# A change to a kernel

A Trainium2 kernel in Tile for eight cores. Each change is traced through the code before it is run; then its result is given, and at the end why.

## The inputs

From the reference program:

~~~python
D_MODEL = 1024
BATCH = 1
SEQ = 2048
DEPTH = 1
MEM_LEN = 256
CHUNK = 64
EPS = 1e-6
MLSTM_HEADS = 4
MLSTM_W = D_MODEL // 2
MLSTM_HD = MLSTM_W // MLSTM_HEADS
CONV_W = 4
F_BIAS_LO = 3.0
F_BIAS_HI = 6.0
GLA_HEADS = 4
GLA_WV = D_MODEL // 2
GLA_WK = GLA_WV // 2
GLA_DK = GLA_WK // GLA_HEADS
GLA_DV = GLA_WV // GLA_HEADS
GLA_RANK = 16
GLA_TAU = 16.0
XATTN_HEADS = 4
XATTN_HD = D_MODEL // XATTN_HEADS
D_FF = 4 * D_MODEL
IN_SPLITS = [MLSTM_W, MLSTM_W, MLSTM_W, MLSTM_W, MLSTM_HEADS, MLSTM_HEADS,
             GLA_WK, GLA_WK, GLA_WV, GLA_WV, GLA_RANK]
D_IN = sum(IN_SPLITS)
IN_SPLIT_IDX = [int(c) for c in np.cumsum(IN_SPLITS)[:-1]]
MIX_W = MLSTM_W + GLA_WV
kernel_name = 'hybrid_mlstm_gla_block'
_drawn_inputs = setup_float32
def setup_float32(seed: int = 0) -> dict:
    key = jax.random.key(0)
    ks = jax.random.split(key, 24)
    f32 = jnp.float32
    def nrm(k, shape, scale):
        return jax.random.normal(k, shape, f32) * scale
    def gain(k, shape):
        return 1.0 + 0.01 * jax.random.normal(k, shape, f32)
    f_bias = (jnp.linspace(F_BIAS_LO, F_BIAS_HI, MLSTM_HEADS, dtype=f32)[None]
              + nrm(ks[6], (DEPTH, MLSTM_HEADS), 0.01))
    return {
        'x': nrm(ks[0], (BATCH, SEQ, D_MODEL), 1.0),
        'mem': nrm(ks[1], (BATCH, MEM_LEN, D_MODEL), 1.0),
        'mix_norm_g': gain(ks[2], (DEPTH, D_MODEL)),
        'w_in': nrm(ks[3], (DEPTH, D_MODEL, D_IN), D_MODEL ** -0.5),
        'conv_w': nrm(ks[4], (DEPTH, CONV_W, 2 * MLSTM_W), CONV_W ** -0.5),
        'conv_b': nrm(ks[5], (DEPTH, 2 * MLSTM_W), 0.01),
        'mlstm_i_b': nrm(ks[7], (DEPTH, MLSTM_HEADS), 0.1),
        'mlstm_f_b': f_bias,
        'mlstm_norm_g': gain(ks[8], (DEPTH, MLSTM_W)),
        'gla_wa2': nrm(ks[9], (DEPTH, GLA_RANK, GLA_WK), GLA_RANK ** -0.5),
        'gla_ba': nrm(ks[10], (DEPTH, GLA_WK), 0.1),
        'gla_norm_g': gain(ks[11], (DEPTH, GLA_WV)),
        'w_out': nrm(ks[12], (DEPTH, MIX_W, D_MODEL), MIX_W ** -0.5),
        'xattn_norm_g': gain(ks[13], (DEPTH, D_MODEL)),
        'mem_norm_g': gain(ks[14], (DEPTH, D_MODEL)),
        'wq_x': nrm(ks[15], (DEPTH, D_MODEL, D_MODEL), D_MODEL ** -0.5),
        'wk_x': nrm(ks[16], (DEPTH, D_MODEL, D_MODEL), D_MODEL ** -0.5),
        'wv_x': nrm(ks[17], (DEPTH, D_MODEL, D_MODEL), D_MODEL ** -0.5),
        'wo_x': nrm(ks[18], (DEPTH, D_MODEL, D_MODEL), D_MODEL ** -0.5),
        'mlp_norm_g': gain(ks[19], (DEPTH, D_MODEL)),
        'w1': nrm(ks[20], (DEPTH, D_MODEL, D_FF), D_MODEL ** -0.5),
        'w2': nrm(ks[21], (DEPTH, D_FF, D_MODEL), D_FF ** -0.5),
        'final_norm_g': gain(ks[22], (D_MODEL,)),
    }
def setup_float32(seed=0):
    import zlib
    import numpy as np
    out = dict(_drawn_inputs(seed))
    spreads = {}
    factors = {'mix_norm_g': 5.368,
     'conv_b': 64.0,
     'mlstm_i_b': 64.0,
     'mlstm_norm_g': 200.0,
     'gla_ba': 3.067,
     'gla_norm_g': 35.018,
     'xattn_norm_g': 23.447,
     'mem_norm_g': 24.349,
     'mlp_norm_g': 177.225,
     'final_norm_g': 178.351}
    for name, (base, spread) in spreads.items():
        noise = np.random.default_rng([zlib.crc32(name.encode()), seed]).standard_normal(out[name].shape)
        drawn = base * np.exp(spread * noise) if base else spread * noise
        out[name] = __import__('jax').numpy.asarray(drawn.astype(out[name].dtype))
    for name, factor in factors.items():
        out[name] = (out[name] * factor).astype(out[name].dtype)
    return out
def setup_inputs():
    return {k: jnp.asarray(v).astype(jnp.bfloat16) for k, v in setup_float32(0).items()}
~~~

## The kernel

This version passes the check below. Parts that the changes do not touch are left out, as marked.

~~~python
import math
from concourse import mybir
import concourse.bass as bass
from concourse.libnrt import PhysicalAddress
from concourse.replica_groups import logical_to_physical_core_id
from concourse.kernels.custom_comms.operand import get_peer_info
A = mybir.AluOpType
AF = mybir.ActivationFunctionType
AX = mybir.AxisListType
BF = mybir.dt.bfloat16
F32 = mybir.dt.float32
H16 = mybir.dt.float16
LN16 = math.log(16.0)
EPS = 1e-6
NEG = -1.0e30
LNC = math.log(0.25 * 128 ** -0.5)
PE = mybir.EngineType.PE
PL = mybir.EngineType.Pool
CORE = ("core_a", "core_b", "hbm")
def input_shard_spec():
    return {
        "x": (None, CORE, None),
        "wk_x": (None, None, CORE),
        "wv_x": (None, None, CORE),
    }
def kernel(tc, ins, outs):
    nc = tc.nc
    out = outs[0]
    G = [list(range(8))]
# ... lines 30 to 33 left out
    with tc.sbuf_pool(name="cst", bufs=1) as cst, \
            tc.sbuf_pool(name="wp", bufs=1) as wp, \
            tc.psum_pool(name="ps", bufs=1) as ps:
        def mm_bank(name):
            return ps.tile([128, 512], F32, name=name, tag="mm", bufs=4)
        def tp_bank(name):
            return ps.tile([128, 8, 128], H16, name=name, tag="tp", bufs=2)
        def sm_bank(name):
            return ps.tile([128, 512], F32, name=name, tag="sm", bufs=2)
        mx_cm = tc.sbuf_pool(name="mix", bufs=1)
        mx_ = mx_cm.__enter__()
        wk = mx_
        DV, AC = mybir.EngineType.DVE, mybir.EngineType.Activation
        ms0 = tc.manual_schedule(engines={PE, PL, DV, AC})
        ms0.__enter__()
        xt = cst.tile([128, 2, 1024], BF, name="xt")
        for t in range(2):
            nc.sync.dma_start(out=xt[:, t, :], in_=x[t * 128:(t + 1) * 128, :])
        vec = cst.tile([50, 128], BF, name="vec")
        vec2 = cst.tile([32, 128], BF, name="vec2")
        voff = {}
        rows = [0, 0]
        def vload(which, key, ap, n):
            row = rows[which]
            (nc.sync, nc.gpsimd)[which].dma_start(out=(vec, vec2)[which][row:row + n, :], in_=ap)
            voff[key] = row + 50 * which
            rows[which] += n
# ... lines 61 to 64 left out
        W_ga = mx_.tile([128, 8, 16], BF, name="w_ga")
        W_if = mx_.tile([128, 8, 8], BF, name="w_if")
# ... lines 67 to 69 left out
        half = cst.tile([128, 16], F32, name="half")
        nc.vector.memset(half[:], -0.5)
        epsc = cst.tile([128, 1], F32, name="epsc")
        nc.vector.memset(epsc[:], EPS)
        ident = cst.tile([128, 128], BF, name="ident")
# ... lines 75 to 77 left out
        identh = cst.tile([128, 128], H16, name="identh")
        nc.vector.tensor_copy(identh[:], ident[:])
        ifb = mx_.tile([4, 2], BF, name="ifb")
        nc.gpsimd.dma_start(out=ifb[:, 0:1], in_=ins["mlstm_i_b"].rearrange("o h -> h o"))
        nc.gpsimd.dma_start(out=ifb[:, 1:2], in_=ins["mlstm_f_b"].rearrange("o h -> h o"))
        wa2 = mx_.tile([16, 256], BF, name="wa2")
        nc.gpsimd.dma_start(out=wa2[:], in_=ins["gla_wa2"][0])
        LV = cst.tile([128, 8, 2, 256], H16, name="LV", tag="x1")
        gW = mx_.tile([128, 8, 80], BF, name="gW")
        nc.vector.memset(gW[:], 0.0)
        Rt = mx_.tile([128, 256], F32, name="Rt")
        nc.vector.memset(Rt[:], 0.0)
        vA = mx_.tile([128, 2, 4, 129], H16, name="vA")
        nc.vector.memset(vA[:, :, :, 128:129], 1.0)
        Sb = mx_.tile([128, 2, 256], H16, name="Sb")
        nc.vector.memset(Sb[:], 0.0)
        RING = 9
        def chunk(name, pieces, shape=None, t=None):
            if t is None:
                t = wp.tile([128, 8, 512], BF, name=name, tag="ring", bufs=RING)
            v = t if shape is None else t[:].rearrange("p a b -> p (a b)")[:, 0:shape[0] * shape[1]].rearrange(
                "p (a b) -> p a b", a=shape[0])
            for (dst, src) in pieces:
                nc.sync.dma_start(out=v[:, dst[0]:dst[1], :], in_=src)
            return v
        def colchunk(name, w, c0, n, parts=4, t=None):
            step = 8 // parts
            return chunk(name, [((i * step, (i + 1) * step),
                                 w[i * step * 128:(i + 1) * step * 128, c0:c0 + n].rearrange("(k p) c -> p k c", p=128))
                                for i in range(parts)], shape=(8, n), t=t)
# ... lines 108 to 115 left out
        memkv = wp.tile([128, 8, 512], BF, name="memkv", tag="ring", bufs=RING)
# ... lines 117 to 122 left out
        fg = cst.tile([128, 1024], BF, name="fg")
# ... lines 124 to 128 left out
        vT = cst.tile([128, 84], F32, name="vT")
        vTb = cst.tile([128, 84], BF, name="vTb")
        def vecT(src, c0, n):
            vps = ps.tile([128, 8, 128], BF, name=f"vps{c0}", tag="tp", bufs=2)
            nc.tensor.transpose(vps[:, 0, 0:n], src[0:n, :], ident[0:n, 0:n])
            nc.vector.tensor_copy(vT[:, c0:c0 + n], vps[:, 0, 0:n])
            nc.vector.tensor_copy(vTb[:, c0:c0 + n], vT[:, c0:c0 + n])
        def vcol(key, i=0):
            return vT[:, voff[key] + i:voff[key] + i + 1]
        def rstd_of(ss, n, scale, name, P=128):
            r = wk.tile([P, n], F32, name=name)
            nc.vector.tensor_scalar(out=r[:], in0=ss, scalar1=scale, scalar2=EPS, op0=A.mult, op1=A.add)
            nc.gpsimd.tensor_tensor(out=r[:], in0=r[:], in1=half[0:P, 0:n], op=A.pow)
            return r
        junk = cst.tile([128, 1024], H16, name="junk")
        def tr_evac(xs, dst, gkey, name, P=128, ks=range(8), nd=5, idt=None, dt=H16, tag="tp", split=True):
            ks = list(ks)
            bufs = {"tp": 2, "mm": 4}[tag]
            ta = ps.tile([128, 8, 128], dt, name=name + "_tp", tag=tag, bufs=bufs)
            tb = ps.tile([128, 8, 128], dt, name=name + "_tq", tag=tag, bufs=bufs) if split else ta
# ... lines 149 to 160 left out
        def norm_r(src, name, P=128):
            ss = wk.tile([P, 1], F32, name=name + "_ss")
            nc.scalar.activation(junk[0:P, :], src, AF.Square, accum_out=ss[:])
            r = wk.tile([P, 1], F32, name=name + "_r")
            nc.scalar.activation(r[:], ss[:], AF.Ln, scale=1.0 / 1024, bias=epsc[0:P, :])
            nc.scalar.activation(r[:], r[:], AF.Exp, scale=-0.5)
            return r
        def rms2(sp, name):
            r = wk.tile([128, 1], F32, name=name)
            nc.vector.tensor_scalar(out=r[:], in0=sp[:, 0:1], scalar1=1.0 / 1024, scalar2=EPS, op0=A.mult, op1=A.add)
            nc.scalar.activation(r[:], sp[:, 1:2], AF.Ln, scale=1.0 / 1024, bias=r[:])
            nc.scalar.activation(r[:], r[:], AF.Exp, scale=-0.5)
            return r
        def norm_ss(src, name):
            ss = wk.tile([128, 1], F32, name=name + "_ss")
            nc.scalar.activation(junk[:], src, AF.Square, scale=1.0 / 32, accum_out=ss[:])
            return ss
        def norm_sc(src, r, name, P=128):
            xs = wk.tile([P, 1024], H16, name=name + "_xs", tag="xs3" if P == 3 else "xs128", bufs=1 if P == 3 else 2)
            nc.vector.tensor_scalar(out=xs[:], in0=src, scalar1=r[:, 0:1], scalar2=None, op0=A.mult)
            return xs
        def norm_xs(src, name, P=128, sq_dve=False, early=False):
            ss = wk.tile([P, 1], F32, name=name + "_ss")
            xs = wk.tile([P, 1024], H16, name=name + "_xs", tag="xs3" if P == 3 else "xs128", bufs=1 if P == 3 else 2)
# ... lines 185 to 189 left out
            if early:
                r = wk.tile([P, 1], F32, name=name + "_r")
# ... lines 192 to 199 left out
        hT = mx_.tile([128, 8, 260], H16, name="hT", tag="t4c")
        def warm(n):
            for i in range(n):
                nc.tensor.matmul(wu[:, 0:128], lhsT=ident[:], rhs=ident[:], start=True, stop=True)
        ifbf = mx_.tile([4, 2], F32, name="ifbf")
        rr = []
        for t in range(2):
            sp = wk.tile([128, 2], F32, name=f"xnss{t}")
# ... lines 208 to 220 left out
        dgc = mx_.tile([128, 8, 3, 128], H16, name="dgc", tag="dg")
# ... lines 222 to 226 left out
        identf = cst.tile([128, 128], F32, name="identf")
        nc.vector.tensor_copy(identf[:], ident[:])
        ones4 = mx_.tile([4, 128], F32, name="ones4")
        nc.vector.memset(ones4[:], 1.0)
        hx = mx_.tile([128, 8, 3], H16, name="hx")
        nc.vector.tensor_copy(hx[:], hT[:, :, 257:260])
        ms0.__exit__(None, None, None)
        EXK = cst.tile([128, 8, 512], H16, name="EXK")
        EXS = mx_.tile([128, 8, 772], H16, name="EXS")
        EXA = mx_.tile([128, 8, 10], F32, name="EXA")
        HX = mx_.tile([128, 8, 24], H16, name="HX")
        with tc.collective(replica_groups=G, shared_outs=[EXK[:], EXS[:], EXA[:], HX[:]], sems=4) as cc:
# ... lines 239 to 253 left out
            mask01 = mx_.tile([128, 384], H16, name="mask01")
# ... lines 255 to 258 left out
            seg = mx_.tile([128, 48], F32, name="seg")
# ... lines 260 to 262 left out
            def conv_mm(W, h, ci, name):
                u = mm_bank(name + "_u")
                for k in range(8):
                    nc.tensor.matmul(u[:, 0:259], lhsT=W[:, k, h * 128:(h + 1) * 128], rhs=hT[:, k, 1:260],
                                     start=(k == 0), stop=(k == 7))
                us = wk.tile([128, 260], H16, name=name + "_us", tag="cy", bufs=2)
                nc.scalar.copy(us[:, 0:259], u[:, 0:259])
                ub = wk.tile([128, 256], F32, name=name + "_ub", tag="cub", bufs=2)
                ubs[name] = nc.scalar.activation(ub[:], u[:, 3:259], AF.Identity, scale=vcol("cw", 24 + ci), bias=vcol("cb", ci))
                return us, ub
            def conv_out(uu, ci, dst, name):
                us, ub = uu
                y = sm_bank(name + "_y")
                for j in range(3):
                    nc.tensor.matmul(y[:, 0:256], lhsT=dgc[:, ci, j, :], rhs=us[:, j:j + 256], start=(j == 0), stop=(j == 2))
                nc.vector.tensor_tensor(out=ub[:], in0=ub[:], in1=y[:, 0:256], op=A.add)
                th = wk.tile([128, 256], F32, name=name + "_th", tag="cth", bufs=2)
                ta = nc.scalar.activation(th[:], ub[:], AF.Tanh, scale=0.5)
                return ta, nc.vector.scalar_tensor_tensor(out=dst, in0=th[:], scalar=1.0, in1=ub[:], op0=A.add,
                                                          op1=A.mult)
            def pair_proj(W, c0, dst, scale, name):
                u = mm_bank(name + "_u")
                for c in range(2):
                    for k in range(8):
                        nc.tensor.matmul(u[:, c * 256:(c + 1) * 256], lhsT=W[:, k, c0 + c * 128:c0 + (c + 1) * 128],
                                         rhs=hT[:, k, 4:260], start=(k == 0), stop=(k == 7))
                nc.scalar.activation(dst[:].rearrange("p c t -> p (c t)"), u[:], AF.Copy, scale=scale)
            def tok_proj(W, t, name, evac, mid=None):
                u = mm_bank(name)
                for k in range(8):
                    if mid is not None and k == 4:
                        mid()
                    nc.tensor.matmul(u[:], lhsT=hT[:, k, 4 + t * 128:132 + t * 128], rhs=W[:, k, :], start=(k == 0),
                                     stop=(k == 7))
                evac(u)
            kT = mx_.tile([128, 4, 256], H16, name="kT")
            qT = mx_.tile([128, 4, 256], H16, name="qT")
            gkT = mx_.tile([128, 2, 256], H16, name="gkT")
            gqT = mx_.tile([128, 2, 256], H16, name="gqT")
            gv = mx_.tile([128, 2, 512], H16, name="gv")
            def mv(t):
                tok_proj(W_mv, t, f"mv{t}", lambda u: nc.scalar.copy(
                    vA[:, t, :, 0:128], u[:].rearrange("p (h e) -> p h e", h=4)))
            def gvp(t):
                tok_proj(W_gv, t, f"gv{t}", lambda u: nc.scalar.copy(gv[:, t, :], u[:]))
            def ku(h):
                return conv_mm(W_mk, h, 4 + h, f"k{h}")
            def kd(h, us):
                return conv_out(us, 4 + h, kT[:, h, :], f"k{h}")
            def qu(h):
                return conv_mm(W_mq, h, h, f"q{h}")
            def qd_(h, us):
                return conv_out(us, h, qT[:, h, :], f"q{h}")
# ... lines 316 to 320 left out
            gaT = mx_.tile([16, 256], H16, name="gaT")
            ga_act = nc.scalar.copy(gaT[:], gps[64:80, 0:256])
            irow = mx_.tile([4, 256], F32, name="irow", tag="r4b")
            nc.vector.tensor_scalar(out=irow[:], in0=gps[0:4, 0:256], scalar1=ifbf[:, 0:1], scalar2=None, op0=A.add)
            zrow = mx_.tile([4, 256], F32, name="zrow", tag="r4a")
            zr_dve = nc.vector.tensor_scalar(out=zrow[:], in0=gps[32:36, 0:256], scalar1=ifbf[:, 1:2], scalar2=None, op0=A.add)
            onesg = mx_.tile([128, 256], F32, name="onesg")
            nc.vector.memset(onesg[:], 1.0)
            pid = nc.vector.partition_id()
            ptab = cst.tile([128, 16], F32, name="ptab")
            nc.vector.memset(ptab[:, 0:8], 1.0)
            nc.vector.memset(ptab[:, 8:16], 0.0)
            pm = cst.tile([128, 8], F32, name="pm")
# ... lines 334 to 340 left out
            def log_sigmoid(z, shape, name):
                az = wk.tile(shape, F32, name=name + "_a", **({"tag": "garg", "bufs": 2} if shape[0] == 128 else {}))
                nc.scalar.activation(az[:], z, AF.Abs)
                nc.scalar.activation(az[:], az[:], AF.Exp, scale=-1.0)
                lns.append(nc.scalar.activation(az[:], az[:], AF.Ln, bias=1.0))
                ls = az
                nc.vector.scalar_tensor_tensor(out=ls[:], in0=z, scalar=0.0, in1=az[:], op0=A.min, op1=A.subtract)
                return ls
            lf = log_sigmoid(zrow[:], [4, 256], "lf")
            zg = wk.tile([128, 512], F32, name="zg", tag="garg", bufs=2)
# ... lines 351 to 356 left out
            Frow = mx_.tile([4, 256], F32, name="Frow")
            nc.vector.tensor_tensor_scan(out=Frow[:], data0=onesg[0:4, :], data1=lf[:], initial=0.0, op0=A.mult, op1=A.add)
            nc.vector.tensor_tensor(out=Rt[0:4, :], in0=irow[:], in1=Frow[:], op=A.subtract)
            Arow = mx_.tile([4, 256], F32, name="Arow", tag="r4b")
            nc.vector.tensor_tensor_scan(out=Arow[:], data0=Rt[0:4, :], data1=Rt[0:4, :], initial=NEG, op0=A.max,
                                         op1=A.max)
            nAr = mx_.tile([4, 256], F32, name="nAr", tag="r4a")
            nc.vector.tensor_scalar(out=nAr[:], in0=Arow[:], scalar1=-1.0, scalar2=None, op0=A.mult)
            cc.wait_inc(semH, incH, acquire=[HX[:]])
            halo = nc.vector.tensor_scalar(out=hT[:, :, 1:4], in0=HX[:, ds((pid + 7) % 8, 1), :].rearrange(
                "p o (k s) -> p (o k) s", k=8), scalar1=pm[:, 0:1], scalar2=None, op0=A.mult)
            NB = mx_.tile([128, 4, 256], F32, name="NB", tag="NB")
            NB2 = mx_.tile([128, 4, 128], F32, name="NB2")
            nAd = nc.dram_tensor("nAd", [1, 4, 256], F32)
# ... lines 371 to 373 left out
            Bc = mx_.tile([128, 2, 256], F32, name="Bc")
# ... lines 375 to 380 left out
            fadiag = mx_.tile([4, 8], F32, name="fadiag")
# ... lines 382 to 387 left out
            cols = mx_.tile([128, 2, 96], F32, name="cols")
            for t in range(2):
                nc.tensor.transpose(cps[:, t * 96:(t + 1) * 96], Rt[0:96, t * 128:(t + 1) * 128], identf[0:96, 0:96])
            mine = mx_.tile([128, 772], H16, name="mine")
            minef = mx_.tile([128, 10], F32, name="minef")
            with tc.issue_after(halo.ins):
                nc.vector.tensor_copy(minef[:, 0:8], cps[:, 256:264])
                nc.vector.tensor_copy(cols[:].rearrange("p t c -> p (t c)"), cps[:, 0:192])
                wcol = mx_.tile([128, 2, 4], F32, name="wcol")
# ... lines 397 to 412 left out
            for half_ in (128, 64, 32):
                n = 128 // half_
                Bv = Bc[:].rearrange("p c (n two s) -> p (c n) two s", two=2, s=half_)
                arg = wk.tile([128, 2 * n, 2, half_], F32, name=f"ga{half_}", tag="garg", bufs=2)
# ... lines 417 to 419 left out
                E = wk.tile([128, 2 * n, 2, half_], H16, name=f"gE{half_}", tag=f"gE{half_}")
# ... lines 421 to 424 left out
            argd = wk.tile([128, 16, 32], F32, name="gad", tag="garg", bufs=2)
# ... lines 426 to 430 left out
            bl16 = mx_.tile([128, 2], F32, name="bl16")
            nc.vector.tensor_scalar(out=bl16[:], in0=minef[:, 8:10], scalar1=1.0 / 16, scalar2=None, op0=A.mult)
            kwT = wk.tile([128, 2, 256], H16, name="kwT", tag="kwT")
# ... lines 434 to 436 left out
            kw = wk.tile([128, 2, 2, 128], H16, name="kw", tag="xs3")
# ... lines 438 to 454 left out
            wks = mx_.tile([128, 2, 4, 128], H16, name="wks", tag="wks")
# ... lines 456 to 477 left out
            W_oq = [wp.tile([128, 8, 512], BF, name=n_, tag="ring", bufs=RING) for n_ in ("w_out0", "w_out1", "w_q0", "w_q1")]
# ... lines 479 to 486 left out
            for t in range(2):
                nc.gpsimd.tensor_scalar(out=mr[t][:], in0=mr[t][:], scalar1=EPS, scalar2=None, op0=A.add)
                nc.gpsimd.tensor_tensor(out=mr[t][:], in0=mr[t][:], in1=half[:, 0:1], op=A.pow)
            cc.wait_inc(semA, incA, acquire=[EXA[:]])
            with tc.issue_after(k2s.ins):
                sc = EXA
                dec = mx_.tile([128, 6, 8], F32, name="dec")
# ... lines 494 to 497 left out
                Pf = mx_.tile([128, 6, 8], F32, name="Pf")
# ... lines 499 to 501 left out
                Gs = mx_.tile([128, 6, 8], F32, name="Gs")
                nc.vector.tensor_tensor(out=Gs[:], in0=Pf[:, :, 7:8].to_broadcast([128, 6, 8]), in1=Pf[:], op=A.subtract)
                L = mx_.tile([128, 8, 4], F32, name="L")
                nc.vector.tensor_tensor(out=L[:], in0=sc[:, :, 0:4], in1=sc[:, :, 4:8], op=A.add)
                nc.vector.tensor_tensor(out=L[:], in0=L[:], in1=Gs[:, 0:4, :].rearrange("p n j -> p j n"), op=A.add)
                pneg = mx_.tile([128, 8], F32, name="pneg")
                nc.vector.tensor_scalar(out=pneg[:], in0=pm[:], scalar1=-1.0, scalar2=-NEG, op0=A.add, op1=A.mult)
                nc.vector.tensor_tensor(out=L[:], in0=L[:], in1=pneg[:].unsqueeze(2).to_broadcast([128, 8, 4]), op=A.add)
                m_in = mx_.tile([128, 4], F32, name="m_in")
                nc.vector.reduce_max(out=m_in[:], in_=L[:].rearrange("p j h -> p h j"), axis=AX.X)
                nc.vector.tensor_tensor(out=m_in[:], in0=m_in[:], in1=Pf[:, 0:4, 7], op=A.max)
                wj = mx_.tile([128, 8, 6], F32, name="wj")
# ... lines 514 to 520 left out
            ab = mx_.tile([128, 2, 3, 4], F32, name="ab")
            Ap = mx_.tile([128, 2, 4], F32, name="Ap")
# ... lines 523 to 533 left out
            dg = mx_.tile([128, 7, 6, 128], H16, name="dg", tag="dg")
# ... lines 535 to 546 left out
            Es = [wk.tile([128, 384], H16, name=f"E{h}", tag="E", bufs=4) for h in range(4)]
            def decay(h):
                nc.scalar.activation(Es[h][:, 0:256], NB[:, h, :], AF.Exp, bias=cols[:, 0, h:h + 1])
                nc.scalar.activation(Es[h][:, 256:384], NB2[:, h, :], AF.Exp, bias=cols[:, 1, h:h + 1])
# ... lines 551 to 553 left out
            tmo = mx_.tile([128, 2, 512], H16, name="tmo")
            ggr = mx_.tile([128, 2, 512], H16, name="ggr")
            def mo_evac(t, u):
                nc.scalar.activation(tmo[:, t, :], u[:], AF.Tanh, scale=0.5)
                nc.vector.tensor_scalar(out=tmo[:, t, :], in0=tmo[:, t, :], scalar1=1.0, scalar2=None, op0=A.add)
            def mo(t):
                tok_proj(W_mo, t, f"mo{t}", lambda u: mo_evac(t, u))
            tanh_last = []
            def gr_evac(t, u):
                th = wk.tile([128, 512], H16, name="grth", tag="grth", bufs=2)
                tanh_last.append(nc.scalar.activation(th[:], u[:], AF.Tanh, scale=0.5))
                nc.vector.scalar_tensor_tensor(out=ggr[:, t, :], in0=th[:], scalar=1.0, in1=u[:], op0=A.add, op1=A.mult)
            Ps = []
            def scoresT(h):
                sT = mm_bank(f"sT{h}")
                nc.tensor.matmul(sT[:, 0:256], lhsT=kT[:, h, 0:128], rhs=qT[:, h, 0:256], start=True, stop=True)
                nc.tensor.matmul(sT[:, 256:384], lhsT=kT[:, h, 128:256], rhs=qT[:, h, 128:256], start=True, stop=True)
                P = Es[h]
                nc.vector.scalar_tensor_tensor(out=P[:], in0=sT[:, 0:384], scalar=math.exp(LNC), in1=Es[h][:],
                                               op0=A.mult, op1=A.mult)
                Ps.append(P)
# ... lines 575 to 584 left out
            numl = mx_.tile([128, 2, 4, 129], F32, name="numl", tag="numl")
            for h in range(4):
                P = Ps[h]
# ... lines 588 to 595 left out
            with tc.issue_after(wjm.ins):
                for half_ in (128, 64, 32):
                    E = gargs[half_]
# ... lines 599 to 607 left out
            Eq = wk.tile([128, 16, 32], BF, name="Eq", tag="gE128")
            nc.scalar.activation(Eq[:], argd[:], AF.Exp, scale=1.0 / 16)
            Ek = wk.tile([128, 16, 32], BF, name="Ek", tag="gE64")
# ... lines 611 to 617 left out
            E0_ = wk.tile([128, 2, 256], H16, name="E0_", tag="gE32")
            nc.scalar.activation(E0_[:], Bc[:], AF.Exp, scale=1.0 / 16)
            q0 = mx_.tile([128, 2, 256], H16, name="q0")
            nc.vector.scalar_tensor_tensor(out=q0[:], in0=E0_[:], scalar=16.0, in1=gqT[:], op0=A.mult, op1=A.mult)
            def hs(tile_, h, a, b):
                p0 = (h % 2) * 64
                return tile_[p0:p0 + 64, h // 2, a:b]
            kw_ = dict(skip_group_check=True)
            PG = mx_.tile([128, 4, 384], H16, name="PG")
            def gla_scores(hp):
                hh = (2 * hp, 2 * hp + 1)
                ATs = {h: mm_bank(f"AT{h}") for h in hh}
                def mm(kt_, qt_, ka, kb, qa, qb, p0, c0, **flags):
                    for h in hh:
                        nc.tensor.matmul(ATs[h][p0:p0 + kb - ka, c0:c0 + qb - qa], lhsT=hs(kt_, h, ka, kb),
                                         rhs=hs(qt_, h, qa, qb), **flags, **kw_)
# ... lines 634 to 643 left out
                for i in range(8):
                    p0 = 32 * (i % 4)
                    mm(kd, qd, 32 * i, 32 * i + 32, 32 * i, 32 * i + 32, p0, p0 if i < 4 else 256 + p0, start=False,
                       stop=(i == 7))
                for h in hh:
                    nc.vector.tensor_tensor(out=PG[:, h, :], in0=ATs[h][:, 0:384], in1=mask01[:], op=A.mult)
            mT = mx_.tile([128, 8, 256], H16, name="mT", tag="t4a")
            mo(1)
            tok_proj(W_gr, 1, "gr1", lambda u: gr_evac(1, u), mid=lambda: gla_scores(0))
            tr_evac(mxs[0], mT[:, :, 0:128], "memg", "mn0", nd=4)
            gla_scores(1)
            mn_last = tr_evac(mxs[1], mT[:, :, 128:256], "memg", "mn1", nd=4)
            with tc.issue_after(mn_last.ins):
                nc.scalar.preload_act_table_set("natural_log_exp_and_others")
            cc.wait_inc(semS, incS, acquire=[EXS[:]])
            Cb = mx_.tile([128, 4, 129], H16, name="Cb")
            cb0 = sm_bank("cb0")
# ... lines 661 to 664 left out
            for (dst, b_, c0, n) in blk:
                for j in range(7):
                    nc.tensor.matmul(dst, lhsT=dg[:, j, b_, :], rhs=EXS[:, j, c0:c0 + n], start=(j == 0), stop=(j == 6))
            nc.vector.tensor_copy(Sb[0:64, :, 0:128], cb1[0:64, 0:256].rearrange("p (c e) -> p c e", c=2))
            nc.vector.tensor_copy(Sb[64:128, :, 128:256], cb1[64:128, 0:256].rearrange("p (c e) -> p c e", c=2))
            nc.scalar.copy(Cb[:, 0:3, :].rearrange("p h e -> p (h e)"), cb0[:, 0:387])
            nc.scalar.copy(Cb[:, 3, :], cb1[:, 256:385])
            x1 = cst.tile([128, 2, 1024], F32, name="x1", tag="x1")
            gm0 = voff["mng"]
            gmf = cst.tile([128, 8], F32, name="gmf")
            nc.vector.tensor_scalar(out=gmf[:], in0=vT[:, gm0:gm0 + 8], scalar1=0.5, scalar2=None, op0=A.mult)
            gmh = cst.tile([128, 8], BF, name="gmh")
            nc.vector.tensor_scalar(out=gmh[:], in0=vT[:, gm0:gm0 + 8], scalar1=0.5, scalar2=None, op0=A.mult)
            ys = []
            nums = wk.tile([128, 2, 4, 129], F32, name="nums", tag="NB")
            def ymm(t):
                y = wk.tile([128, 1024], H16, name=f"y{t}", tag="xs128", bufs=2)
                ys.append(y)
                og = mm_bank(f"og{t}")
                for h in range(4):
                    nc.tensor.matmul(og[:, h * 128:(h + 1) * 128], lhsT=PG[:, h, t * 128:(t + 1) * 128],
                                     rhs=gv[:, 0, h * 128:(h + 1) * 128], start=(h == 0), stop=False, **kw_)
                    if t == 1:
                        nc.tensor.matmul(og[:, h * 128:(h + 1) * 128], lhsT=PG[:, h, 256:384],
                                         rhs=gv[:, 1, h * 128:(h + 1) * 128], start=False, stop=False, **kw_)
                for c in range(2):
                    nc.tensor.matmul(og[:, c * 256:(c + 1) * 256], lhsT=q0[:, c, t * 128:(t + 1) * 128],
                                     rhs=Sb[:, c, :], start=False, stop=(c == 1), **kw_)
                ibs = []
                for hp in range(2):
                    ib = sm_bank(f"ib{t}{hp}")
                    ibs.append(ib)
                    for h2 in range(2):
                        h = hp * 2 + h2
                        nc.tensor.matmul(ib[:, h2 * 129:(h2 + 1) * 129], lhsT=qT[:, h, t * 128:(t + 1) * 128],
                                         rhs=Cb[:, h, :], start=True, stop=True)
                return y, og, ibs
            yst = {}
            def yel_a(t, y, og, ibs):
                num = nums[:, t]
                ss = wk.tile([128, 8], F32, name=f"hss{t}")
                rs = wk.tile([128, 8], F32, name=f"hr{t}")
                yst[t] = (ss, rs)
                for h in range(4):
                    nc.scalar.activation(junk[:, 128:256], og[:, h * 128:(h + 1) * 128], AF.Square,
                                         accum_out=ss[:, 4 + h:5 + h])
                nc.scalar.activation(rs[:, 4:8], ss[:, 4:8], AF.Ln, scale=1.0 / 128, bias=epsc[:])
                nc.scalar.activation(rs[:, 4:8], rs[:, 4:8], AF.Exp, scale=-0.5)
                for h in range(4):
                    nc.vector.scalar_tensor_tensor(out=num[:, h, :], in0=ibs[h // 2][:, h % 2 * 129:(h % 2 + 1) * 129],
                                                   scalar=ab[:, t, 1, h:h + 1], in1=numl[:, t, h, :], op0=A.mult,
                                                   op1=A.add)
                for h in range(4):
                    nc.vector.scalar_tensor_tensor(out=y[:, 512 + h * 128:640 + h * 128],
                                                   in0=og[:, h * 128:(h + 1) * 128], scalar=rs[:, 4 + h:5 + h],
                                                   in1=ggr[:, t, h * 128:(h + 1) * 128], op0=A.mult, op1=A.mult)
            def yel_b(t, y, og, ibs):
                num = nums[:, t]
                ss, rs = yst[t]
                for h in range(4):
                    nc.scalar.activation(junk[:, 0:128], num[:, h, 0:128], AF.Square, accum_out=ss[:, h:h + 1])
                rd = wk.tile([128, 4], F32, name=f"rd{t}")
                nc.vector.scalar_tensor_tensor(out=rd[:], in0=num[:, :, 128], scalar=-1.0, in1=num[:, :, 128],
                                               op0=A.mult, op1=A.max)
                nc.vector.tensor_tensor(out=rd[:], in0=rd[:], in1=ab[:, t, 2, :], op=A.max)
                nc.vector.scalar_tensor_tensor(out=rd[:], in0=rd[:], scalar=EPS, in1=rd[:], op0=A.mult, op1=A.mult)
                nc.vector.scalar_tensor_tensor(out=rs[:, 0:4], in0=ss[:, 0:4], scalar=1.0 / 128, in1=rd[:],
                                               op0=A.mult, op1=A.add)
                nc.scalar.activation(rs[:, 0:4], rs[:, 0:4], AF.Ln)
                nc.scalar.activation(rs[:, 0:4], rs[:, 0:4], AF.Exp, scale=-0.5)
                for h in range(4):
                    nc.vector.scalar_tensor_tensor(out=y[:, h * 128:(h + 1) * 128], in0=num[:, h, 0:128],
                                                   scalar=rs[:, h:h + 1], in1=tmo[:, t, h * 128:(h + 1) * 128],
                                                   op0=A.mult, op1=A.mult)
            ym0 = ymm(0)
            minek = cst.tile([128, 512], H16, name="minek")
            kvp = mm_bank("kvp")
            for k in range(8):
                nc.tensor.matmul(kvp[:, 0:256], lhsT=wkv[:, 0, k, :], rhs=mT[:, k, :], start=(k == 0), stop=(k == 7))
            ym1 = ymm(1)
            for t in range(2):
                for k in range(8):
                    nc.tensor.matmul(kvp[:, 256 + t * 128:384 + t * 128], lhsT=mT[:, k, t * 128:(t + 1) * 128],
                                     rhs=wkv[:, 1, k, :], start=(k == 0), stop=(k == 7))
            W_o = [colchunk(f"w_out{i}", ins["w_out"][0], i * 512, 512, t=W_oq[i]) for i in range(2)]
# ... lines 750 to 752 left out
            yT = mx_.tile([128, 2, 8, 128], H16, name="yT", tag="t4a")
            def y_tr(t, g, act=False):
                tp = tp_bank(f"yt{t}{g}")
                for k in range(4):
                    nc.tensor.transpose(tp[:, k, :], ys[t][:, (4 * g + k) * 128:(4 * g + k + 1) * 128], identh[:])
                if act:
                    for k in range(4):
                        nc.scalar.activation(yT[:, t, 4 * g + k], tp[:, k], AF.Copy, scale=gmf[:, 4 * g + k:4 * g + k + 1])
                else:
                    nc.vector.tensor_tensor(out=yT[:, t, 4 * g:4 * g + 4], in0=tp[:, 0:4],
                                            in1=gmh[:, 4 * g:4 * g + 4].unsqueeze(2).to_broadcast([128, 4, 128]), op=A.mult)
            def keep_clock(bank, n):
                for i in range(n):
                    nc.tensor.matmul(bank[:, 0:128], lhsT=ident[:], rhs=ident[:], start=True, stop=True)
            xT = cst.tile([128, 2, 8, 128], H16, name="xT")
            wos, sps = {}, {}
            def wo_g(t, i):
                if (t, i) not in wos:
                    wos[t, i] = mm_bank(f"wo{t}{i}")
                for k in (4, 5, 6, 7):
                    nc.tensor.matmul(wos[t, i][:], lhsT=yT[:, t, k, :], rhs=W_o[i][:, k, :], start=(k == 4), stop=False)
            def wo_m(t, i):
                o = wos[t, i]
                for k in range(4):
                    nc.tensor.matmul(o[:], lhsT=yT[:, t, k, :], rhs=W_o[i][:, k, :], start=False, stop=(k == 3))
                if i == 0:
                    sps[t] = wk.tile([128, 2], F32, name=f"x1ss{t}")
                xv = x1[:, t, i * 512:(i + 1) * 512]
                nc.vector.tensor_tensor(out=xv, in0=o[:], in1=xt[:, t, i * 512:(i + 1) * 512], op=A.add)
                nc.scalar.activation(junk[:, 0:512], xv, AF.Square, accum_out=sps[t][:, i:i + 1])
            xss = {}
            def x1_scale(t, r):
                xs = xt[:, t, :].bitcast(H16)
                nc.vector.tensor_scalar(out=xs, in0=x1[:, t, :], scalar1=r[:, 0:1], scalar2=None, op0=A.mult)
                xss[t] = xs
            wos[0, 0] = mm_bank("wo00")
            yel_a(0, *ym0)
            y_tr(0, 1)
            yel_b(0, *ym0)
            keep_clock(wos[0, 0], 8)
# ... lines 793 to 795 left out
            y_tr(0, 0)
            y_tr(1, 1, act=True)
            yel_b(1, *ym1)
            wos[1, 0] = mm_bank("wo10")
            keep_clock(wos[1, 0], 6)
            wo_m(0, 0)
            wo_m(0, 1)
            x1_scale(0, rms2(sps[0], "x1r0"))
            nc.scalar.copy(minek[:], kvp[:])
            incK = cc.remote_dma_broadcast_einops(EXK[:], minek[:], remote_sem=semK, repeat="R p f -> S p R f")
            y_tr(1, 0)
# ... lines 807 to 811 left out
            x1_scale(1, rms2(sps[1], "x1r1"))
            cc.wait_inc(semK, incK, acquire=[EXK[:]])
        ms.__exit__(None, None, None)
        mx_cm.__exit__(None, None, None)
        late_cm = tc.sbuf_pool(name="late", bufs=1, reuse_waits="tile")
        late = late_cm.__enter__()
        wk = late
        ms = tc.manual_schedule(engines={PE})
        ms.__enter__()
        qx = late.tile([128, 2, 8, 128], H16, name="qx")
        aT = late.tile([128, 2, 8, 128], H16, name="aT")
        x2 = x1
        x2T = late.tile([128, 2, 8, 128], BF, name="x2T")
        hT1 = late.tile([128, 32, 2, 128], BF, name="hT1")
        sm = wk.tile([128, 2, 4], F32, name="smx")
        mx = wk.tile([128, 2, 4], F32, name="mx")
        Pms = [wk.tile([128, 4, 256], H16, name=f"Pm{t}") for t in range(2)]
        def wq(t, i, mid=None):
            q_ = mm_bank(f"xq{t}{i}")
            for c in range(4):
                if mid is not None and c == 2:
                    mid()
                for k in range(8):
                    nc.tensor.matmul(q_[:, c * 128:(c + 1) * 128], lhsT=W_q[i][:, k, c * 128:(c + 1) * 128],
                                     rhs=xT[:, t, k, :], start=(k == 0), stop=(k == 7))
            nc.scalar.copy(qx[:, t, i * 4:(i + 1) * 4, :].rearrange("p c t -> p (c t)"), q_[:])
        def scores(t, i):
            s_ = mm_bank(f"sc{t}{i}")
            for h2 in range(2):
                h = i * 2 + h2
                for c in range(2):
                    nc.tensor.matmul(s_[:, h2 * 256:(h2 + 1) * 256], lhsT=qx[:, t, 2 * h + c, :],
                                     rhs=EXK[:, 2 * h + c, 0:256], start=(c == 0), stop=(c == 1))
            m_ = mx[:, t, i * 2:i * 2 + 2]
            nc.vector.reduce_max(out=m_, in_=s_[:].rearrange("p (h m) -> p h m", h=2), axis=AX.X)
            nc.vector.tensor_scalar(out=m_, in0=m_, scalar1=-1.0 / 16, scalar2=None, op0=A.mult)
            for h2 in range(2):
                h = i * 2 + h2
                nc.scalar.activation(Pms[t][:, h, :], s_[:, h2 * 256:(h2 + 1) * 256], AF.Exp, bias=mx[:, t, h:h + 1],
                                     scale=1.0 / 16, accum_out=sm[:, t, h:h + 1])
            nc.vector.reciprocal(sm[:, t, i * 2:i * 2 + 2], sm[:, t, i * 2:i * 2 + 2])
            for h2 in range(2):
# ... lines 854 to 856 left out
        def att_t(t):
            tps = [tp_bank(f"pt{t}{g}") for g in range(2)]
            PT = wk.tile([128, 8, 128], H16, name=f"PT{t}", tag="PT", bufs=2)
            for h in range(4):
                for m in range(2):
                    nc.tensor.transpose(tps[h // 2][:, h * 2 + m, :], Pms[t][:, h, m * 128:(m + 1) * 128], identh[:])
            nc.vector.tensor_copy(PT[:, 0:4], tps[0][:, 0:4])
            nc.scalar.copy(PT[:, 4:8], tps[1][:, 4:8])
            return PT
        def att_v(t, PT):
            for i in range(2):
                a_ = mm_bank(f"av{t}{i}")
                for c in range(4):
                    d = i * 4 + c
                    h = d // 2
                    for m in range(2):
                        nc.tensor.matmul(a_[:, c * 128:(c + 1) * 128],
                                         lhsT=EXK[:, d, 256 + m * 128:384 + m * 128], rhs=PT[:, h * 2 + m, :],
                                         start=(m == 0), stop=(m == 1))
                (nc.scalar.copy if i == 0 else nc.vector.tensor_copy)(
                    aT[:, t, i * 4:(i + 1) * 4, :].rearrange("p c t -> p (c t)"), a_[:])
        r2 = {}
        def xo(t):
            sp = wk.tile([128, 2], F32, name=f"x2ss{t}")
            xb = wk.tile([128, 1024], BF, name=f"x2b{t}")
            def part(i, mid=None):
                o = mm_bank(f"xo{t}{i}")
                for k in range(8):
                    if mid is not None and k == 6:
                        mid()
                    nc.tensor.matmul(o[:], lhsT=aT[:, t, k, :], rhs=W_xo[i][:, k, :], start=(k == 0), stop=(k == 7))
                xv = x2[:, t, i * 512:(i + 1) * 512]
                nc.vector.tensor_tensor(out=xv, in0=o[:], in1=xv, op=A.add)
                nc.scalar.copy(xb[:, i * 512:(i + 1) * 512], xv)
            def fin():
                for i in range(2):
                    nc.scalar.activation(junk[:, 0:512], x2[:, t, i * 512:(i + 1) * 512], AF.Square,
                                         accum_out=sp[:, i:i + 1])
                r = wk.tile([128, 1], F32, name=f"x2r{t}")
                nc.vector.tensor_scalar(out=r[:], in0=sp[:, 0:1], scalar1=1.0 / 1024, scalar2=EPS, op0=A.mult, op1=A.add)
                nc.vector.scalar_tensor_tensor(out=r[:], in0=sp[:, 1:2], scalar=1.0 / 1024, in1=r[:], op0=A.mult, op1=A.add)
                nc.vector.reciprocal(r[:], r[:])
                r2[t] = r
                return xb
            return part, fin
        def x2tr(t, xb, i):
            tr_evac(xb, x2T[:, t], "mlpg", f"x2n{t}{i}", ks=range(i * 4, i * 4 + 4), nd=3 - i, idt=ident, dt=BF, split=False)
        def w1(t, i):
            h_ = mm_bank(f"h1_{t}{i}")
            for c in range(4):
                for k in range(8):
                    nc.tensor.matmul(h_[:, c * 128:(c + 1) * 128], lhsT=W_1[i][:, k, c * 128:(c + 1) * 128],
                                     rhs=x2T[:, t, k, :], start=(k == 0), stop=(k == 7))
            r_ = wk.tile([128, 512], BF, name="relu", tag="relu", bufs=3)
            nc.scalar.activation(r_[:], h_[:], AF.Relu)
            nc.vector.tensor_tensor(out=hT1[:, i * 4:(i + 1) * 4, t, :],
                                    in0=r_[:].rearrange("p (c t) -> p c t", c=4),
                                    in1=r_[:].rearrange("p (c t) -> p c t", c=4), op=A.mult)
# ... lines 915 to 939 left out
        for n_ in (64, 32):
            fgr[n_] = late.tile([128, 8 * n_], BF, name=f"fgr{n_}")
# ... lines 942 to 944 left out
        OUTS = [late.tile([128, 8, 512 if i < 2 else 256], BF, name=f"OUT{i}") for i in range(6)]
        with tc.collective(replica_groups=G, shared_outs=[o_[:] for o_ in OUTS], sems=6) as cc:
# ... lines 947 to 954 left out
            for n_ in (64, 32):
                sel = late.tile([128, 128], F32, name=f"sel{n_}")
# ... lines 957 to 960 left out
                selb[n_] = late.tile([128, 128], BF, name=f"selb{n_}")
                nc.vector.tensor_copy(selb[n_][:], sel[:])
            x2g, r2g = [], []
            for (g, (s0, n_)) in enumerate(grps):
                xr = late.tile([128, 8 * n_], F32, name=f"x2g{g}")
                rr_ = late.tile([128, 1], F32, name=f"r2g{g}")
# ... lines 967 to 972 left out
            def send(fo, pieces, osl):
                for arm in tc.SwitchCoreId([PL, mybir.EngineType.SP], n=128):
# ... lines 975 to 983 left out
                    if rank == 0:
                        for (q, c0, n) in pieces:
                            cc.wait_inc(cc.sems[q], sum(bin(p_.peer_dma_mask).count("1") for p_ in to0),
                                        acquire=[OUTS[q][:]])
                            for (dst, src) in osl(q, c0, n):
                                nc.sync.dma_start(out=dst, in_=src)
            outv = out[0].rearrange("(r t p) d -> t p r d", t=2, p=128)
            sp = wk.tile([128, 2], F32, name="fss0")
            fo = wk.tile([128, 1024], BF, name="fo0")
# ... lines 993 to 1007 left out
            def finish(g, sp, xg):
# ... lines 1009 to 1011 left out
                fo = wk.tile([128, w_], BF, name=f"fog{g}")
                r = wk.tile([128, 1], F32, name=f"fr1{g}")
                sps_ = sm_bank(f"gsp{g}")
                if g < 2:
                    hl = wk.tile([128, 4], BF, name=f"hl{g}")
# ... lines 1017 to 1035 left out
            for (g, (s0, n_)) in enumerate(grps):
                w_ = 8 * n_
                hw = w_ // 2
                sp = wk.tile([128, 2], F32, name=f"gss{g}")
                xg = wk.tile([128, hw], F32, name=f"xg{g}")
# ... lines 1041 to 1064 left out
~~~

## The check

Each version is built for the chip and then run in the instruction-level simulator with its race detector on. The run must end, and the outputs must be finite and agree with the reference within bounds. A version can fail by a data race, a semaphore race, a deadlock, NaN or inf, wrong values, a read of memory that it has not written, or a refusal by the build. The simulator fills memory that was never written with NaN and refuses most reads of bytes that still belong to an earlier tile. Tile gives a tile its slot at its first write; tiles of one tag take their slots in the order in which the code first writes them, while other ready work may be reordered; a deadlock over slots is found when the kernel is built.

## Change 1, to the kernel above

~~~diff
--- before.py
+++ after.py
@@ -699,17 +699,21 @@
                         nc.tensor.matmul(ib[:, h2 * 129:(h2 + 1) * 129], lhsT=qT[:, h, t * 128:(t + 1) * 128],
                                          rhs=Cb[:, h, :], start=True, stop=True)
                 return y, og, ibs
-            yst = {}
+            yst, yex = {}, {}
             def yel_a(t, y, og, ibs):
                 num = nums[:, t]
                 ss = wk.tile([128, 8], F32, name=f"hss{t}")
                 rs = wk.tile([128, 8], F32, name=f"hr{t}")
                 yst[t] = (ss, rs)
-                for h in range(4):
+                for h in range(2):
                     nc.scalar.activation(junk[:, 128:256], og[:, h * 128:(h + 1) * 128], AF.Square,
                                          accum_out=ss[:, 4 + h:5 + h])
+                for h in (2, 3):
+                    nc.vector.scalar_tensor_tensor(out=junk[:, 512:640], in0=og[:, h * 128:(h + 1) * 128], scalar=1.0,
+                                                   in1=og[:, h * 128:(h + 1) * 128], op0=A.mult, op1=A.mult,
+                                                   accum_out=ss[:, 4 + h:5 + h])
                 nc.scalar.activation(rs[:, 4:8], ss[:, 4:8], AF.Ln, scale=1.0 / 128, bias=epsc[:])
-                nc.scalar.activation(rs[:, 4:8], rs[:, 4:8], AF.Exp, scale=-0.5)
+                yex[t] = nc.scalar.activation(rs[:, 4:8], rs[:, 4:8], AF.Exp, scale=-0.5)
                 for h in range(4):
                     nc.vector.scalar_tensor_tensor(out=num[:, h, :], in0=ibs[h // 2][:, h % 2 * 129:(h % 2 + 1) * 129],
                                                    scalar=ab[:, t, 1, h:h + 1], in1=numl[:, t, h, :], op0=A.mult,
@@ -721,8 +725,9 @@
             def yel_b(t, y, og, ibs):
                 num = nums[:, t]
                 ss, rs = yst[t]
-                for h in range(4):
-                    nc.scalar.activation(junk[:, 0:128], num[:, h, 0:128], AF.Square, accum_out=ss[:, h:h + 1])
+                with tc.issue_after(yex[t].ins):
+                    for h in range(4):
+                        nc.scalar.activation(junk[:, 0:128], num[:, h, 0:128], AF.Square, accum_out=ss[:, h:h + 1])
                 rd = wk.tile([128, 4], F32, name=f"rd{t}")
                 nc.vector.scalar_tensor_tensor(out=rd[:], in0=num[:, :, 128], scalar=-1.0, in1=num[:, :, 128],
                                                op0=A.mult, op1=A.max)
@@ -733,7 +738,7 @@
                 nc.scalar.activation(rs[:, 0:4], rs[:, 0:4], AF.Ln)
                 nc.scalar.activation(rs[:, 0:4], rs[:, 0:4], AF.Exp, scale=-0.5)
                 for h in range(4):
-                    nc.vector.scalar_tensor_tensor(out=y[:, h * 128:(h + 1) * 128], in0=num[:, h, 0:128],
+                    (nc.vector, nc.gpsimd)[h % 2].scalar_tensor_tensor(out=y[:, h * 128:(h + 1) * 128], in0=num[:, h, 0:128],
                                                    scalar=rs[:, h:h + 1], in1=tmo[:, t, h * 128:(h + 1) * 128],
                                                    op0=A.mult, op1=A.mult)
             ym0 = ymm(0)
@@ -742,7 +747,7 @@
             for k in range(8):
                 nc.tensor.matmul(kvp[:, 0:256], lhsT=wkv[:, 0, k, :], rhs=mT[:, k, :], start=(k == 0), stop=(k == 7))
             ym1 = ymm(1)
-            for t in range(2):
+            def kvp_v(t):
                 for k in range(8):
                     nc.tensor.matmul(kvp[:, 256 + t * 128:384 + t * 128], lhsT=mT[:, k, t * 128:(t + 1) * 128],
                                      rhs=wkv[:, 1, k, :], start=(k == 0), stop=(k == 7))
@@ -751,16 +756,16 @@
             W_xo = [colchunk(f"w_xo{i}", ins["wo_x"][0], i * 512, 512) for i in range(2)]
             W_1 = [colchunk(f"w1_{i}", ins["w1"][0], i * 512, 512) for i in range(8)]
             yT = mx_.tile([128, 2, 8, 128], H16, name="yT", tag="t4a")
-            def y_tr(t, g, act=False):
+            def y_tr(t, g, nd):
                 tp = tp_bank(f"yt{t}{g}")
                 for k in range(4):
                     nc.tensor.transpose(tp[:, k, :], ys[t][:, (4 * g + k) * 128:(4 * g + k + 1) * 128], identh[:])
-                if act:
-                    for k in range(4):
-                        nc.scalar.activation(yT[:, t, 4 * g + k], tp[:, k], AF.Copy, scale=gmf[:, 4 * g + k:4 * g + k + 1])
-                else:
-                    nc.vector.tensor_tensor(out=yT[:, t, 4 * g:4 * g + 4], in0=tp[:, 0:4],
-                                            in1=gmh[:, 4 * g:4 * g + 4].unsqueeze(2).to_broadcast([128, 4, 128]), op=A.mult)
+                if nd:
+                    nc.vector.tensor_tensor(out=yT[:, t, 4 * g:4 * g + nd], in0=tp[:, 0:nd],
+                                            in1=gmh[:, 4 * g:4 * g + nd].unsqueeze(2).to_broadcast([128, nd, 128]),
+                                            op=A.mult)
+                for k in range(nd, 4):
+                    nc.scalar.activation(yT[:, t, 4 * g + k], tp[:, k], AF.Copy, scale=gmf[:, 4 * g + k:4 * g + k + 1])
             def keep_clock(bank, n):
                 for i in range(n):
                     nc.tensor.matmul(bank[:, 0:128], lhsT=ident[:], rhs=ident[:], start=True, stop=True)
@@ -785,25 +790,23 @@
                 xs = xt[:, t, :].bitcast(H16)
                 nc.vector.tensor_scalar(out=xs, in0=x1[:, t, :], scalar1=r[:, 0:1], scalar2=None, op0=A.mult)
                 xss[t] = xs
-            wos[0, 0] = mm_bank("wo00")
             yel_a(0, *ym0)
-            y_tr(0, 1)
+            y_tr(0, 1, 4)
+            kvp_v(0)
             yel_b(0, *ym0)
-            keep_clock(wos[0, 0], 8)
             yel_a(1, *ym1)
             wo_g(0, 0)
             wo_g(0, 1)
-            y_tr(0, 0)
-            y_tr(1, 1, act=True)
+            y_tr(0, 0, 2)
+            kvp_v(1)
+            nc.scalar.copy(minek[:], kvp[:])
+            incK = cc.remote_dma_broadcast_einops(EXK[:], minek[:], remote_sem=semK, repeat="R p f -> S p R f")
             yel_b(1, *ym1)
-            wos[1, 0] = mm_bank("wo10")
-            keep_clock(wos[1, 0], 6)
             wo_m(0, 0)
+            y_tr(1, 1, 0)
             wo_m(0, 1)
             x1_scale(0, rms2(sps[0], "x1r0"))
-            nc.scalar.copy(minek[:], kvp[:])
-            incK = cc.remote_dma_broadcast_einops(EXK[:], minek[:], remote_sem=semK, repeat="R p f -> S p R f")
-            y_tr(1, 0)
+            y_tr(1, 0, 2)
             wo_g(1, 0)
             wo_g(1, 1)
             wo_m(1, 0)
~~~

### Trace

1. The diff, in order.
   - Hunk 1: `yel_a` squares heads 0 and 1 of `og` on ScalarE and heads 2 and 3 on VectorE into `junk[:, 512:640]` with `accum_out=ss[...]`. The `Exp` is saved in `yex[t]`.
   - Hunk 2: `yel_b` puts its four squares inside `issue_after(yex[t].ins)`.
   - Hunk 3: heads 1 and 3 of the mLSTM `y` write move to `nc.gpsimd`.
   - Hunk 4: the V half of `kvp` becomes a function `kvp_v(t)`, no longer run at that place. It reads `mT` (pool `mix`, tag `t4a`) and `wkv`, and writes `kvp[:, 256:512]` (tag `mm`).
   - Hunk 5: `y_tr(t, g, nd)` splits the evacuation into `yT` (tag `t4a`): `nd` blocks on VectorE, the rest on ScalarE.
   - Hunk 6: the driver. `keep_clock` calls and the early `mm_bank` calls go, `kvp_v(0)` follows `y_tr(0, 1, 4)`, and `kvp_v(1)`, the `minek` copy and the broadcast follow `y_tr(0, 0, 2)`. `y_tr(1, 1, 0)` moves between the two `wo_m(0, .)` calls.

2. Operands of the new square. The lines are `in0=og[:, h * 128:(h + 1) * 128]` and `in1=og[:, h * 128:(h + 1) * 128]`. `og` comes from `mm_bank`, so both tensor inputs lie in PSUM. Does VectorE accept that? The Trainium skill's PSUM page says that a VectorE instruction may take at most one tensor input from PSUM, and that given two the second is read as zeros with no error. On that account `ss[:, 6:8]` becomes 0, `rs[:, 6:8]` becomes (1e-6)^-0.5 = 1000, and GLA heads 2 and 3 are scaled wrongly. Every other printed `scalar_tensor_tensor` has at most one PSUM tensor input: `gr_evac` pairs `th` with `u`, and the `y` write pairs `og` with `ggr`. This is a real fault. Whether a builder check or the values would show it is not settled by the printed lines.

3. `junk` and `ss`. ScalarE writes `junk[:, 128:256]`, VectorE writes `junk[:, 512:640]`, and nobody reads either. `ss` columns 4, 5 come from ScalarE and 6, 7 from VectorE, and all four are read by the `Ln` of `ss[:, 4:8]` through a tracked dependency. ScalarE and VectorE both read the `og` bank, and same-bank pairs within a tensor are serialized under Tile. No race here.

4. `issue_after(yex[t].ins)`. `yex[t]` is set in `yel_a(t)`, and the calls run `yel_a(0)`, `yel_b(0)`, `yel_a(1)`, `yel_b(1)`. So the key exists each time. The edge is on ScalarE, from the squares back to an earlier `Exp` that depends only on `og` and `ss`. The squares read `num`, which that `Exp` does not need. No cycle arises.

5. The GpSimd write. `num` is in `nums` (SBUF), `tmo` and `y` are SBUF tiles, and `rs` is an SBUF column. GpSimd touches no PSUM, so the memory rule holds. Heads 1 and 3 write `y[:, 128:256]` and `y[:, 384:512]`, disjoint from VectorE's columns. The transposes of `y_tr(t, 0)` follow both through tracked writes.

6. The `mm` slots, four of them. First writes run `og0`, `kvp`, `og1`, `wo00`, `wo01`, `wo10`, `wo11`.
   - `wo00` is now first written in `wo_g(0, 0)`, from `if (t, i) not in wos`. At that point `wos` is empty, so it creates its bank. Any fourth slot depends on the AT banks, released by their `PG` evacuation.
   - `wo01` can take the slot of `og0`, whose last readers are in `yel_a(0)`, called earlier.
   - `wo10` can take the slot of `kvp`, released by the `minek` copy, which now comes before `wo_g(1, 0)`.
   - `wo11` can take the slot of `og1`, read only in `yel_a(1)`.
   This order holds by itself.

7. The `sm` slots, two. `ib10` can take the slot of `ib00`, read by `yel_a(0)`. Those reads need `ib00`, `numl`, `ab` and, as the first write of `nums`, the `NB` slot, whose printed readers, in `decay`, come earlier in the code. `ymm(1)` on TensorE can therefore proceed. The split of the squares does not lie between them.

8. The `t4a` slot. `mT` is `mx_.tile([128, 8, 256], H16, name="mT", tag="t4a")` and `yT` is `mx_.tile([128, 2, 8, 128], H16, name="yT", tag="t4a")`. The pool is `tc.sbuf_pool(name="mix", bufs=1)`, and neither call overrides `bufs`, so there is one slot. `yT` gets it only when `mT` has been released, which requires all readers of `mT`. In the old code both V-half loops stood before the first `y_tr`. Where are the readers now? `kvp[:, 0:256]` is early, but `kvp_v(0)` and `kvp_v(1)` read `lhsT=mT[:, k, t * 128:(t + 1) * 128]`, and both follow the first write of `yT`.

9. The order on TensorE, by hand:
   - `y_tr(0, 1, 4)`: four transposes into a `tp` bank; they read `ys[0]`, not `yT`.
   - Its evacuation on VectorE, `yT[:, 0, 4:8]`, is the first write of `yT` and waits for `mT`'s release.
   - `kvp_v(0)`: eight matmuls, k = 0 to 7, on `mT[:, k, 0:128]`. No `yT`, so they run.
   - `wo_g(0, 0)`: k = 4, 5, 6, 7 with `lhsT=yT[:, 0, k, :]`. These wait for the VectorE evacuation.
   - `wo_g(0, 1)`: the same wait.
   - `y_tr(0, 0, 2)`: four transposes.
   - `kvp_v(1)`: k = 0 to 7 on `mT[:, k, 128:256]`, the last readers of `mT`.

10. Does this close into a cycle? `wo_g(0, 0)` waits for `yT`; the `yT` write waits for the slot; the slot waits for `kvp_v(1)`; `kvp_v(1)` stands behind `wo_g(0, 0)` on TensorE. Could TensorE take `kvp_v(1)` early? Its data is ready. The block is closed by `ms.__exit__(None, None, None)`, and both other printed manual schedules include `PE`; the line that opens this one is left out. The `keep_clock` matmuls in the old text and the `mid` hooks only make sense where TensorE keeps program order. With that order the wait cannot be satisfied, and it does not depend on timing. The hardware's reordering is no help either: the skill's TensorE page lets only LDWEIGHTS be pulled ahead, matmuls keeping program order.

11. The other moved pieces. `minek` is copied after both `kvp_v` calls in program order, so all 512 columns would be written first. The broadcast to `EXK` is still matched by `cc.wait_inc(semK, incK, acquire=[EXK[:]])` at the end, with one send only. `EXK` has no printed reader before `scores`.

12. `y_tr` with its new counts. `nd=4` leaves `range(4, 4)` empty. `nd=2` writes blocks 0, 1 on VectorE and 2, 3 on ScalarE. `nd=0` skips VectorE and copies four on ScalarE. `wo_m(0, .)` reads `yT[:, 0, 0:4]`, written by `y_tr(0, 0, 2)`. `y_tr(1, 1, 0)` precedes `wo_g(1, 0)`. Every block is covered once.

13. Ranking. Two faults stand: the double PSUM input of step 2 and the slot cycle of steps 8 to 10. The cycle arises while the schedule is made, before any value is computed, so wrong values from step 2 could not appear first. Only a check at instruction creation would come sooner, and no printed line shows one. The forecast is a deadlock over the single `t4a` slot, with a build refusal over the two PSUM inputs as the alternative.

Verdict before the run: it deadlocks (chance of passing: 4 in 100).

### Result

The version was refused by the build.

~~~text
AssertionError: scalar_tensor_tensor: in0 and in1 cannot both be in PSUM; an instruction reads at most one non-scalar input from PSUM (copy one to SBUF first)
~~~

## Trying a fix

Step 2 found it: `in0` and `in1` of the refused `scalar_tensor_tensor` are both `og`, for heads 2 and 3. One input needs an SBUF copy; `num` is unwritten then and holds F32. Steps 8 to 10 still bite: `yT` must leave `t4a`; `t4c`, left by `hT`, fits its 4096 bytes.

~~~diff
--- before.py
+++ after.py
@@ -710,6 +710,7 @@
                                          accum_out=ss[:, 4 + h:5 + h])
                 for h in (2, 3):
+                    nc.vector.tensor_copy(num[:, h, 0:128], og[:, h * 128:(h + 1) * 128])
                     nc.vector.scalar_tensor_tensor(out=junk[:, 512:640], in0=og[:, h * 128:(h + 1) * 128], scalar=1.0,
-                                                   in1=og[:, h * 128:(h + 1) * 128], op0=A.mult, op1=A.mult,
+                                                   in1=num[:, h, 0:128], op0=A.mult, op1=A.mult,
                                                    accum_out=ss[:, 4 + h:5 + h])
                 nc.scalar.activation(rs[:, 4:8], ss[:, 4:8], AF.Ln, scale=1.0 / 128, bias=epsc[:])
@@ -756,5 +757,5 @@
             W_xo = [colchunk(f"w_xo{i}", ins["wo_x"][0], i * 512, 512) for i in range(2)]
             W_1 = [colchunk(f"w1_{i}", ins["w1"][0], i * 512, 512) for i in range(8)]
-            yT = mx_.tile([128, 2, 8, 128], H16, name="yT", tag="t4a")
+            yT = mx_.tile([128, 2, 8, 128], H16, name="yT", tag="t4c")
             def y_tr(t, g, nd):
                 tp = tp_bank(f"yt{t}{g}")
~~~

Each square now reads one PSUM input and one exact F32 copy, which the later write of `num` replaces. `yT` waits only for `hT`, whose last printed readers, `mo(1)` and `gr1`, precede it, so the wait for `kvp_v(1)` is gone. `t4c` already holds 4160 bytes, so space does not grow. Remaining risks are a left-out user of `t4c`, GpSimd's support for `scalar_tensor_tensor`, and the sum in `accum_out`. A pass is likely. Chance of passing: 77 in 100.

The patched version was refused by the build.

~~~text
ValueError: I-1208: Engine Pool is invalid for TensorScalarPtr instruction. Must be DVE. A scalar_tensor_tensor runs only on the Vector engine (DVE), and the compiler refuses the program. Use nc.vector.scalar_tensor_tensor
~~~

### A second try, on top of the first

The run shows the first fault gone: the build passed the VectorE square and stopped at another line of the change, which that fault hid; the slot cure is not yet judged. `I-1208` says that Pool cannot run this instruction, since a `scalar_tensor_tensor` runs only on DVE. The change wrote `(nc.vector, nc.gpsimd)[h % 2].scalar_tensor_tensor` in `yel_b`, so heads 1 and 3 go to Pool for both t, four refused instructions; step 5 had checked only memory and columns. No other printed line gives Pool this form. The repair has to keep those heads on GpSimd with instructions it takes. Printed code already runs `nc.gpsimd.tensor_tensor`. Two of them do: `num` times the broadcast `rs` column, in place in F32, then times `tmo` into `y`. A `tensor_scalar` with a pointer scalar is avoided, as the message names TensorScalarPtr.

~~~diff
--- before.py
+++ after.py
@@ -740,7 +740,13 @@
                 nc.scalar.activation(rs[:, 0:4], rs[:, 0:4], AF.Exp, scale=-0.5)
                 for h in range(4):
-                    (nc.vector, nc.gpsimd)[h % 2].scalar_tensor_tensor(out=y[:, h * 128:(h + 1) * 128], in0=num[:, h, 0:128],
-                                                   scalar=rs[:, h:h + 1], in1=tmo[:, t, h * 128:(h + 1) * 128],
-                                                   op0=A.mult, op1=A.mult)
+                    if h % 2:
+                        nc.gpsimd.tensor_tensor(out=num[:, h, 0:128], in0=num[:, h, 0:128],
+                                                in1=rs[:, h:h + 1].to_broadcast([128, 128]), op=A.mult)
+                        nc.gpsimd.tensor_tensor(out=y[:, h * 128:(h + 1) * 128], in0=num[:, h, 0:128],
+                                                in1=tmo[:, t, h * 128:(h + 1) * 128], op=A.mult)
+                    else:
+                        nc.vector.scalar_tensor_tensor(out=y[:, h * 128:(h + 1) * 128], in0=num[:, h, 0:128],
+                                                       scalar=rs[:, h:h + 1], in1=tmo[:, t, h * 128:(h + 1) * 128],
+                                                       op0=A.mult, op1=A.mult)
             ym0 = ymm(0)
             minek = cst.tile([128, 512], H16, name="minek")
~~~

Pool now gets only `tensor_tensor` multiplies on SBUF operands, and the product is the same, kept in F32 until `y`. Overwriting `num` is safe: its squares and column 128 are read earlier in the code or lie outside the slice, and no later reader follows. The new risks are the step-0 broadcast and the mixed dtypes on Pool. The move of `yT` to `t4c` is still untested against left-out lines. A pass is likely. Chance of passing: 82 in 100.

The patched version passed the check.

The pass confirms both repairs and shows no deadlock. Together they cure both refusals, though the patched version was not run on a chip. It gives up single instructions: an extra copy per VectorE square, two GpSimd multiplies for each of heads 1 and 3. "The repair has to keep those heads on GpSimd" is too strong: `nc.vector.scalar_tensor_tensor` for all four heads, as before the change, also meets `I-1208`, but takes back that part of the change. No run tested the `t4c` hunk alone or showed the cycle, and left-out users of `t4c` were not seen. "`yT` must leave `t4a`" is too strong: `kvp_v(1)` ahead of `wo_g(0, 0)` removes that cycle too.

## Why change 1 failed

The rule decides: a VectorE instruction takes at most one tensor input from PSUM. It comes from the assertion; the Trainium skill's PSUM page agrees and adds that the second would read as zeros without an error. Before the change, `AF.Square` took one tensor input. The second fault's rule is that a `scalar_tensor_tensor` runs on VectorE alone; the `y` write kept it on `nc.vector` for all four heads.

On a chip. The build refuses this version, so no program exists and nothing reaches a chip.

The trace in hindsight. Step 2 found the cause, but closed with "Whether a builder check or the values would show it is not settled by the printed lines". Step 13 then ranked the `t4a` cycle first because "no printed line shows one". It assumed without checking that a refusal of the illegal operand pair is less likely than the deadlock. The check's list names refusal by the build, and an operand test most likely comes before scheduling.

Step 5 tested the GpSimd write for memory and columns but not for whether the engine runs that instruction, so it missed the second fault. Step 13's "Two faults stand" left it out.

Steps 8 to 10 name a slot cycle: one `t4a` slot, `wo_g(0, 0)` waiting for `yT`, `kvp_v(1)` still to read `mT` behind it. Both refusals came without a deadlock report, and `yT` had already moved to `t4c` in the first try. That the cycle would deadlock is likely, but not run.

Step 6 stands. Step 7's last sentence holds for the data only: in code order the two VectorE squares stand before the reads of `ib00`, but they need only `og0`, so they close no cycle.

To carry over. When work is moved to another engine, check first whether that engine accepts the instruction and from which pool each tensor input comes; two tensor inputs from PSUM in one VectorE instruction (a pointer scalar does not count), or a `scalar_tensor_tensor` on GpSimd, are refused by the build, most likely ahead of any slot deadlock in the same change.
